# A change to a kernel

A Trainium2 kernel in raw Bass. Each change is traced through the code before it is run; then its result is given, and at the end why.

## The inputs

From the reference program:

~~~python
D_MODEL = 1024
BATCH = 1
SEQ = 1024
DEPTH = 1
DEC_BATCH = 8
DEC_SEQ = 1
PAST_LEN = 8192
PAGE_SIZE = 128
EPS = 1e-6
D_S5 = D_MODEL // 2
S5_GROUP_CH = 16
S5_GROUPS = D_S5 // S5_GROUP_CH
S5_STATE = 64
D_LRU = D_MODEL // 2
LRU_HEADS = 8
LRU_BW = D_LRU // LRU_HEADS
CONV_W = 4
LRU_C = 8.0
PEER_HEADS = 8
PEER_DQ = 256
PEER_DK = PEER_DQ // 2
N_KEYS = 128
N_EXPERTS = N_KEYS * N_KEYS
PEER_TOPK = 16
PEER_BLOCK = 128
D_IN = D_S5 + 2 * D_LRU + 2 * D_MODEL
SPLITS = (D_S5, D_S5 + D_LRU, D_S5 + 2 * D_LRU, D_S5 + 2 * D_LRU + D_MODEL)
kernel_name = "hybrid_s5_rglru_peer_step"
~~~

The reference program's inputs, by name, type and shape:

~~~text
x_prompt: float32 [1, 1024, 1024]
x_sample: float32 [8, 1, 1024]
state_s5_re: float32 [1, 8, 32, 64]
state_s5_im: float32 [1, 8, 32, 64]
state_lru_h: float32 [1, 8, 512]
state_conv: float32 [1, 8, 3, 512]
w_in: float32 [1, 1024, 3584]
s5_lam_re: float32 [1, 32, 64]
s5_lam_im: float32 [1, 32, 64]
s5_log_dt: float32 [1, 32]
s5_b_re: float32 [1, 32, 64, 16]
s5_b_im: float32 [1, 32, 64, 16]
s5_c_re: float32 [1, 32, 16, 64]
s5_c_im: float32 [1, 32, 16, 64]
s5_d: float32 [1, 512]
s5_w_glu: float32 [1, 512, 512]
s5_b_glu: float32 [1, 512]
conv_w: float32 [1, 4, 512]
conv_b: float32 [1, 512]
lru_w_a: float32 [1, 8, 64, 64]
lru_b_a: float32 [1, 8, 64]
lru_w_x: float32 [1, 8, 64, 64]
lru_b_x: float32 [1, 8, 64]
lru_lam: float32 [1, 8, 64]
w_proj_a: float32 [1, 512, 1024]
w_proj_b: float32 [1, 512, 1024]
w_out: float32 [1, 1024, 1024]
norm_mix: float32 [1, 1024]
norm_ffn: float32 [1, 1024]
peer_w_q: float32 [1, 1024, 2048]
peer_keys: float32 [1, 8, 2, 128, 128]
peer_u: float32 [1, 16384, 1024]
peer_v: float32 [1, 16384, 1024]
norm_final: float32 [1024]
~~~

## The kernel

This version passes the check below. Parts that the changes do not touch are left out, as marked.

~~~python
from contextlib import ExitStack
import numpy as np
import concourse.bass as bass
from concourse import mybir
F32 = mybir.dt.float32
U32 = mybir.dt.uint32
I32 = mybir.dt.int32
ALU = mybir.AluOpType
ACT = mybir.ActivationFunctionType
AX = mybir.AxisListType.X
P = 128
D = 1024
KT = D // P
SEQ = 1024
NS = 8
TOK = SEQ + NS
TILES = SEQ // P
C = 256
CH = SEQ // C
N = C + NS
SEG = 64
EPS = 1e-6
DB = 512
QT = DB // P
SJ = 16
CONV = 4
HEADS = 8
TOPK = 16
NKEY = 128
RING = 4
SLOTS = 28 + 4 + 8 + 8 + 16
# ... lines 32 to 38 stand in the diff
BH = TOPK // PAIR
OWN = 4 * BH
OLD = BC - OWN
# ... lines 42 to 48 stand in the diff
SA = PAIR * (SB_AT + 1)
U_U, U_XL, U_YL, U_GATE, U_GA, U_GB, U_GLU, U_MIX, U_OUT, U_Q, UNITS = 0, 4, 8, 12, 20, 28, 36, 40, 48, 56, 72
EVACS = 56
U_MIX0, U_OUT0, U_Q0, U_MIX1, U_OUT1, U_Q1, UNITS0 = 36, 44, 52, 56, 64, 72, 88
SLOTS0 = UNITS0 - 4
TRUNK = 28
EVACS0 = 56
LAST_FIRST = (6, 7, 0, 1, 2, 3, 4, 5)
AT_GATE, AT_GLU, AT_MIX, AT_OUT, AT_X2, AT_TR, AT_PROJ, AT_Q = 20, 51, 53, 62, 71, 74, 75, 81
SECOND_AT = 10
TRUNK_W = [("w_in", m) for m in range(28)] + [("w_glu", m) for m in range(4)]
# ... lines 60 to 68 stand in the diff
    return WEIGHTS[l] if c else WEIGHTS0[l]
def home(c, l):
    kept = RESIDENT if c else HOMES
    return HOMES.index(weight(c, l)) if weight(c, l) in kept else None
RINGED = [[l for l in range(SLOTS if c else SLOTS0) if home(c, l) is None] for c in range(CH)]
# ... lines 74 to 158 left out
def columns(c):
    return C if c < CH - 1 else N
# ... lines 161 to 180 left out
    def take(self, *dims, dt=F32):
        n = int(np.prod(dims))
        v = self.tensor[:, self.at:self.at + n]
        self.at += n
        if dt != F32:
            v = v.bitcast(dt)
        if len(dims) == 2:
            v = v.rearrange("p (a b) -> p a b", a=dims[0])
        elif len(dims) == 3:
            v = v.rearrange("p (a b c) -> p a b c", a=dims[0], b=dims[1])
        return v
def build(nc, i_, o_):
    with ExitStack() as ctx:
        ARENA = 56784
        arena = ctx.enter_context(nc.sbuf_tensor("arena", [P, ARENA], F32))
        psum = ctx.enter_context(nc.psum_tensor("psum", [P, 8, 512], F32))
        hn_dram = nc.dram_tensor("hn_scratch", (NS, D), F32, kind="Internal").ap()
# ... lines 198 to 200 left out
        T = Arena(arena)
        cosT = T.take(SJ, SEG)
        sinT = T.take(SJ, SEG)
        s5_at = T.at
        rc = T.take(2, C)
        rs = T.take(2, C)
        rv = T.take(2, C)
        hb = [T.take(2, 2, 2 * SEG + 1) for _ in range(2)]
# ... lines 209 to 215 stand in the diff
        ga = T.take(KT, N)
        gb_at = T.at
        gb = T.take(KT, N)
        us_at = T.at
        uS = T.take(QT, N)
        xl = Arena(arena, gb_at).take(QT, N + CONV - 1)
        xc = T.take(QT, N)
        gy = T.take(QT, N)
        lru_at = T.at
        rT = T.take(QT, N)
        yS = T.take(QT, N)
        tok_at = T.at
        iT = T.take(QT, N)
        sT = T.take(QT, N)
        x_tok = Arena(arena, tok_at).take(2, D)
        assert tok_at + 2 * D <= T.at
        hn1 = yS.rearrange("p a b -> p (a b)")[:, 0:D]
        hns = rT.rearrange("p a b -> p (a b)")[:, 0:D]
        q_at = Arena(arena, us_at)
        qT = q_at.take(2, N)
        sS8 = q_at.take(2, NKEY)
        kb = gy.rearrange("p a b -> p (a b)")[:, 0:8 * NKEY].rearrange("p (b h n) -> p b h n", b=2, n=NKEY)
        assert q_at.at <= us_at + QT * N
        ring = T.take(RING, D)
        rstd = rT.rearrange("p a b -> p (a b)")[:, 0:N]
        ident = T.take(P)
        ones = T.take(1).to_broadcast([P, P])
        bd = T.take(QT, 2, HP)
        ident2 = T.take(HP)
# ... lines 245 to 251 left out
        carr = T.take(2, SJ)
        mid = T.take(2, 2)
        midt = [T.take(2, 2) for _ in range(2)]
        lcar = T.take(QT)
        cSmp = T.take(QT, NS)
        sconv = T.take(QT, CONV - 1, NS)
        slru = T.take(QT, NS)
        dum = T.take(NS)
        convb, dskip, bglu = prm[:, 0:4], prm[:, 4:8], prm[:, 8:12]
        sp2n = T.take(QT)
        bgate, lam, sp2 = prm[:, 12:20], prm[:, 20:24], prm[:, 24:28]
        hbias = prm[:, 8:20]
        convw = prm[:, 28:40]
        convw3 = T.take(QT)
        S = Arena(arena, s5_at)
        lre, lim, ldt, th = (S.take(SJ) for _ in range(4))
        e0, e1, e2, e3, e4, e5 = (S.take(SJ) for _ in range(6))
        fre, fim = S.take(SJ), S.take(SJ)
        ei = S.take(SJ, dt=I32)
        TA, TB = SEG // 8, 8
        NT = TA + TB + 1
# ... lines 273 to 275 left out
        q2 = S.take(SJ, NT)
        sc = S.take(2, SJ, NT)
        assert S.at <= s5_end
        W = Arena(arena, T.at)
        ztmp = W.take(QT, 6)
        braw = W.take(2, SJ, 16)
        craw = cT[:, 2:4]
        bp = [W.take(2, SJ, 32) for _ in range(2)]
# ... lines 284 to 289 stand in the diff
        R = Arena(arena, T.at)
        uvring = R.take(UV, 2 * D)
        hn = [R.take(D) for _ in range(2)]
        acc = [R.take(D) for _ in range(2)]
        rows_ = uvring.rearrange("p a b -> p (a b)")
# ... lines 295 to 301 stand in the diff
        idxn = R.take(2 * HEADS, TOPK, dt=U32)
        gn = R.take(2 * HEADS, TOPK)
        dots_ = R.take(DOTS, PAIR)
        ac = R.take(DOTS, PAIR)
        wt = R.take(DOTS, PAIR)
        ss2, rt2 = R.take(1), R.take(1)
# ... lines 308 to 315 left out
        kb0 = xc.rearrange("p a b -> p (a b)")[:, QT * N - 4 * NKEY:QT * N].rearrange("p (h s n) -> p h s n", h=2, s=2)
        sS = xc.rearrange("p a b -> p (a b)")[:, 0:4 * NKEY].rearrange("p (a b) -> p a b", a=4)
        nfs = hT_all[:, 0:D]
# ... lines 319 to 338 left out
        const_ok = sem("const_ok")
# ... lines 340 to 346 left out
        wt_ok, kt_ok, s5_ok = sem("wt_ok"), sem("kt_ok"), sem("s5_ok")
# ... lines 348 to 383 left out
        u_used = sem("u_used")
# ... lines 385 to 401 left out
        YB = [psum[:, 4, :], psum[:, 5, :]]
        OUTB = [PB, YB, SB]
        MIXB = [SB, YB]
        GLUB = SB + YB
        PV = psum[:, 6:8, :]
        PVf = PV.rearrange("p a b -> p (a b)")
# ... lines 408 to 413 left out
        def flat(v):
            return v.rearrange("p a b -> p (a b)")
        raw = flat(gb)[:, 0:KT * C].rearrange("p (a b) -> p a b", a=KT)
# ... lines 417 to 522 left out
        def _(pool):
            pool.memset(ident, 0.0).then_inc(cz, 1)
            pool.memset(ones[:, 0:1], 1.0).then_inc(const_ok, 1)
            pool.memset(halo, 0.0).then_inc(halo_ok, 1)
            pool.wait_ge(cz, 1)
            pool.affine_select(out=ident, in_=ident, compare_op=ALU.not_equal, fill=1.0, base=0,
# ... lines 529 to 535 stand in the diff
                                             (iota, [[1, 16]], 0, 0), (mk, [[-16, NS]], 0, 1)):
                pool.iota(out, pattern, base=base, channel_multiplier=mult,
                          allow_small_or_imprecise_dtypes=True).then_inc(const_ok, 1)
            def gather(r, column):
                pool.indirect_dma_start(uvring[:, r], None, i_["uv"],
                                        bass.IndirectOffsetOnAxis(column, 0)).then_inc(uv_in[r], 16)
# ... lines 542 to 552 left out
            def gathers(c, first, last):
                for i in range(first, last):
# ... lines 555 to 558 left out
                    if c == 0 and MIX_AT <= i * 2 * D < LATER_AT:
                        m = 2 * i - MIX_AT // D
                        pool.wait_ge(unit, U_MIX1 + LAST_FIRST.index(m + 1) + 1)
                    elif c == 0 and i * 2 * D == LATER_AT:
                        pool.wait_ge(unit, U_OUT1 + 2)
                    gather_to(place(c, i), flat(idxn)[:, i:i + 1])
# ... lines 565 to 573 left out
        def _(act):
            def af(out, in_, f, **kw):
                return nc.scalar.activation(out, in_, f, **kw)
            def norm_squares(c, n, half):
# ... lines 578 to 580 left out
                ks = slice(KT // 2 * half, KT // 2 * half + KT // 2)
# ... lines 582 to 585 left out
            def weigh(c, b):
                r = b % DOTS
# ... lines 588 to 590 left out
                for k in range(PAIR):
                    i = PAIR * b + k
                    ins = af(wt[:, r, k:k + 1], ac[:, r, k:k + 1], ACT.Copy, scale=flat(gn)[:, i:i + 1])
# ... lines 594 to 597 left out
                for k in range(PAIR):
                    if not on_dve(SLOT * c + PAIR * b + k):
                        ins = af(dg[:, PAIR * (b % 2) + k], ident2, ACT.Copy, scale=wt[:, r, k:k + 1])
                ins.then_inc(dg_ok, 1)
            def weigh_last():
                c, b, i = CH - 1, BC - 1, SLOT - PAIR
                r = b % DOTS
# ... lines 605 to 607 left out
                af(wt[:, r, 0:1], ac[:, r, 0:1], ACT.Copy, scale=flat(gn)[:, i:i + 1])
                act.drain()
                act.wait_ge(v_pe, pe_slots(c, i - PAIR))
                af(dg[:, PAIR * (b % 2)], ident2, ACT.Copy, scale=wt[:, r, 0:1]).then_inc(dg_ok, 1)
# ... lines 612 to 614 left out
                af(wt[:, r, 1:2], ac[:, r, 1:2], ACT.Copy, scale=flat(gn)[:, i + 1:i + 2]).then_inc(w_ok, 1)
                af(rt2, ones[:, 0:1], ACT.Sqrt)
            def batches(c, lo, hi, prev):
                for s in range(lo, hi):
# ... lines 619 to 627 left out
                    elif stage == 4 and (fc, t) == (CH - 1, 1):
                        rows = o_["y_prompt"][fc * C + t * P:fc * C + t * P + P, :]
                        for half in range(2):
                            cols = slice(512 * half, 512 * half + 512)
                            act.wait_ge(yo_ok, 2 * CH + half)
                            act.dma_start(rows[:, cols], acc[t][:, cols]).then_inc(y_out[t], 16)
# ... lines 634 to 636 left out
                    if s == SECOND_AT:
# ... lines 638 to 640 left out
                        af(acc[1], x_tok[:, 0], ACT.Copy)
                        af(hn[1], hn1, ACT.Copy).then_inc(second_ok, 1)
# ... lines 643 to 647 left out
            def sample():
                act.wait_ge(turn_ok, 1)
                for h in range(0, HEADS, PAIR):
# ... lines 651 to 653 left out
                    for k in range(PAIR):
                        af(wS[:, h + k:h + k + 1], acS[:, h + k:h + k + 1], ACT.Copy, scale=gS[:, h + k:h + k + 1])
                    act.drain()
                    for k in range(PAIR):
                        af(w8[:, h + k], mk2, ACT.Copy, scale=wS[:, h + k:h + k + 1]).then_inc(w8_ok, 1)
# ... lines 659 to 664 left out
            def z(c, q, last, upto):
# ... lines 666 to 669 left out
                ins = af(parities(yS[:, q, 0:C]), halves(YB[q % 2][:, 0:C]), ACT.Gelu_apprx_tanh)
                if last:
                    ins = af(yS[:, q, C:N], YB[q % 2][:, C:N], ACT.Gelu_apprx_tanh)
# ... lines 673 to 682 left out
            def first_lists(upto):
                def query(u, h, s, dst):
                    act.wait_ge(unit, u + 1)
                    af(dst, PB[s][:, 0:dst.shape[1]], ACT.Copy).then_inc(evac, 1)
                def scores(n, lists_, src):
                    act.wait_ge(s_mm, n + 1)
                    at = 0
                    if n < HEADS:
                        if n == 0:
                            act.wait_ge(root_ok, 1)
                        af(flat(sS[:, 0:2]), src[:, 0:2 * NKEY], ACT.Copy, scale=ss[:, 0:1])
                        at = 2
                    if lists_ > at:
                        af(flat(sS[:, at:lists_]), src[:, at * NKEY:lists_ * NKEY], ACT.Copy)
# ... lines 697 to 703 left out
                def columns_of(n, t, banks):
                    act.wait_ge(tr_ok, n + 1)
                    af(gb[:, :, P * t:P * t + P], banks.rearrange("p a (k b) -> p (a k) b", b=P), ACT.Copy)
                    act.drain()
                    act.sem_inc(tr_ev, 1)
                def glu(q, n, cols):
                    act.wait_ge(glu_mm, n + 1)
                    af(rT[:, q, cols], GLUB[q][:, 0:P], ACT.Tanh, scale=0.5, bias=bglu[:, q:q + 1]).then_inc(glu_ev, 1)
                for q in range(QT):
                    glu(q, q, slice(0, P))
                square_sum(0, 0, P, uvring[:, 0, 0:D])
                act.sem_inc(sq2_ok, 1)
                act.wait_ge(tr_ok, 1)
                for k in range(KT // 2):
                    af(gb[:, k, 0:P], x2T[:, P * k:P * k + P], ACT.Copy, scale=nffnT[:, k:k + 1])
                act.drain()
                act.sem_inc(tr_ev, 1)
                for q in range(QT):
                    glu(q, QT + q, slice(P, C))
                root(0, 0)
                for h in range(2):
# ... lines 725 to 728 left out
                    scores(h, 2, PV[:, h])
# ... lines 730 to 732 left out
                square_sum(0, 1, P, flat(ga)[:, D:2 * D])
# ... lines 734 to 737 left out
                for h in range(2, HEADS):
# ... lines 739 to 749 left out
                    scores(h, 4, YB[h % 2])
# ... lines 751 to 757 left out
                scores(HEADS, 4, YB[0])
# ... lines 759 to 761 left out
            def chunk(c, last):
                n = N if last else C
# ... lines 764 to 770 left out
                for q in range(QT):
# ... lines 772 to 777 left out
                    ins = af(halves(uS[:, q, 0:C]), parities(PB[q % 2][:, 0:C]), ACT.Copy)
                    if last:
                        ins = af(uS[:, q, C:N], PB[q % 2][:, C:N], ACT.Copy)
# ... lines 781 to 784 left out
                if last:
                    act.drain()
                    for r in range(4):
                        rows = slice(32 * r, 32 * r + 32)
                        af(uDiag[rows, :, NS * r:NS * r + NS], uS[rows, :, C:N], ACT.Copy).then_inc(smp_in, 1)
                act.wait_ge(halo_ok, c + 1)
                af(xl[:, :, 0:CONV - 1], halo, ACT.Copy)
                for q in range(QT):
                    upto(at_in(U_XL + q) + 1)
                    act.wait_ge(unit, units(c) + U_XL + q + 1)
                    af(xl[:, q, CONV - 1:CONV - 1 + n], PB[q % 2][:, 0:n], ACT.Copy).then_inc(evac, 1)
                for q in range(QT):
# ... lines 797 to 799 left out
                    act.wait_ge(unit, units(c) + U_YL + q + 1)
                    af(gy[:, q, 0:n], PB[q % 2][:, 0:n], ACT.Gelu_apprx_tanh).then_inc(evac, 1)
                    if first and q == 0:
                        act.wait_ge(bt_mm, 1)
                        for k, bank in enumerate(SB + YB):
# ... lines 805 to 816 stand in the diff
                    act.drain()
                    for q in range(QT):
                        af(rT[:, q, 0:n], rT[:, q, 0:n], ACT.Exp, scale=sp2n[:, q:q + 1], bias=sp2n[:, q:q + 1])
                def mixing_gate(m):
                    u = ga_unit(c, m)
                    act.wait_ge(unit, units(c) + u + 1)
# ... lines 823 to 825 left out
                    af(dst, PB[u % 2][:, 0:n], ACT.Tanh, scale=0.5).then_inc(evac, 1)
                for q in range(QT):
# ... lines 828 to 830 left out
                    for s, dst in ((0, rT), (1, iT)):
                        u = gate_unit(c, q, s)
                        act.wait_ge(unit, units(c) + u + 1)
                        af(dst[:, q, 0:n], PB[u % 2][:, 0:n], ACT.Tanh, scale=0.5,
# ... lines 835 to 860 left out
                for q in range(QT):
                    act.wait_ge(unit, units(c) + U_GLU + q + 1)
                    af(rT[:, q, 0:n], PB[q % 2][:, 0:n], ACT.Tanh, scale=0.5, bias=bglu[:, q:q + 1]).then_inc(evac, 1)
                upto(AT_X2)
                for t, rn, r0 in rows_of(last):
                    square_sum(c, t, rn, flat(gb)[:, 0:D])
# ... lines 867 to 876 left out
                for t, banks in ((0, psum[:, 2:4]), (1, psum[:, 4:6])):
                    af(gb[:, :, P * t:P * t + P], banks.rearrange("p a (k b) -> p (a k) b", b=P), ACT.Copy)
                if last:
                    af(gb[:, :, C:N], psum[:, 0, 0:KT * NS].rearrange("p (k b) -> p k b", b=NS), ACT.Copy)
                act.drain()
                act.sem_inc(tr_ev, 1)
                for h in range(HEADS):
                    for s in range(2):
# ... lines 885 to 890 left out
                        af(qT[:, s, 0:n], PB[s][:, 0:n], ACT.Copy).then_inc(evac, 1)
# ... lines 892 to 896 left out
                    af(flat(sS), YB[h % 2], ACT.Copy)
                    if last:
                        if h:
                            act.wait_ge(s8_out, 16 * h)
                        af(flat(sS8[0:NS]), SB[h % 2][0:NS, 0:2 * NKEY], ACT.Copy)
                    act.drain()
                    act.sem_inc(s_ev, 1)
                    if last:
                        act.dma_start(s8_dram[:, h, :], flat(sS8[0:NS])).then_inc(s8_out, 16)
# ... lines 906 to 908 left out
                if last:
                    act.wait_ge(s8_out, 16 * HEADS)
                    act.dma_start(flat(sS[0:NS * HEADS, 0:2]), s8_dram.rearrange("t h k -> (t h) k")).then_inc(s8_in, 16)
# ... lines 912 to 915 left out
            for k in range(KT):
                af(raw[:, k], hT[0][:, k], ACT.Copy, scale=nmix[:, k:k + 1]).then_inc(raw_in, 1)
# ... lines 918 to 921 left out
            act.wait_ge(const_ok, CONSTS)
# ... lines 923 to 934 left out
        def _(dve):
            V = nc.vector
            def tt(out, a, b, op):
                return V.tensor_tensor(out, a, b, op)
            def ts(out, a, s1, s2=None, op0=ALU.mult, op1=ALU.add):
                if s2 is None:
                    return V.tensor_scalar(out, a, s1, None, op0)
                return V.tensor_scalar(out, a, s1, s2, op0, op1)
            def stt(out, a, s1, b, op0=ALU.mult, op1=ALU.add):
                return V.scalar_tensor_tensor(out=out, in0=a, scalar=s1, in1=b, op0=op0, op1=op1)
# ... lines 945 to 948 left out
            def norm_mean(c, n):
                dve.wait_ge(ss_ok, c + 1)
                ts(rstd[:, 0:n], SB[0][:, 0:n], 1.0 / D, EPS).then_inc(ms_ok, 1)
# ... lines 952 to 955 left out
            def norm_scale(c, n, ks):
                for k in ks:
                    stt(hT[c][:, k, 0:n], hT[c][:, k, 0:n], nmix[:, k:k + 1], rstd[:, 0:n], ALU.mult, ALU.mult).then_inc(hT_ok, 1)
# ... lines 959 to 963 left out
            chain(
                lambda: ts(e0, ldt, -87.0, 88.0, ALU.max, ALU.min),
                lambda: ts(e1, e0, 1.4426950408889634, MAGIC, ALU.mult, ALU.add),
                lambda: ts(e1, e1, MAGIC, None, ALU.subtract),
                lambda: V.scalar_tensor_tensor(out=e2, in0=e1, scalar=-LN2H, in1=e0, op0=ALU.mult, op1=ALU.add),
                lambda: V.scalar_tensor_tensor(out=e2, in0=e1, scalar=-LN2L, in1=e2, op0=ALU.mult, op1=ALU.add),
                lambda: ts(e3, e2, 1.0 / 5040),
            )
            for coef in (1.0 / 720, 1.0 / 120, 1.0 / 24, 1.0 / 6, 0.5, 1.0):
                chain(lambda: stt(e3, e3, coef, e2, ALU.add, ALU.mult))
            chain(lambda: ts(e3, e3, 1.0, None, ALU.add))
            norm_mean(0, C)
            chain(
                lambda: ts(e1, e1, 127.0, 8388608.0, ALU.add, ALU.mult),
# ... lines 978 to 981 left out
                lambda: ts(e0, e0, -0.5),
                lambda: ts(hbias, hbias, 0.5),
            )
            def first_units(q):
                dve.wait_ge(unit, U_U + q + 1)
                tt(halves(uS[:, q, 0:C]), parities(PB[q % 2][:, 0:C]), parities(rstd[:, 0:C]), ALU.mult).then_inc(raw_ok, 1)
# ... lines 988 to 991 left out
            dve.wait_ge(const_ok, CONSTS)
            zl = [ztmp[:, :, k] for k in range(6)]
            chain(
                lambda: ts(zl[2], lam, -1.0),
                lambda: tt(zl[3], lam, zl[2], ALU.min),
                lambda: V.tensor_copy(zl[0], zl[3]),
                lambda: ts(zl[5], zl[2], 0.0, None, ALU.max),
# ... lines 999 to 1005 left out
            chain(
                lambda: ts(e2, th, 4097.0),
# ... lines 1008 to 1012 left out
                lambda: tt(q2, q0, q1, ALU.add),
                lambda: ts(q2, q2, 1.0 / 6.283185307179586, MAGIC),
                lambda: ts(q2, q2, MAGIC, None, ALU.subtract),
                lambda: V.scalar_tensor_tensor(out=q0, in0=q2, scalar=-C1, in1=q0, op0=ALU.mult, op1=ALU.add),
                lambda: V.scalar_tensor_tensor(out=q0, in0=q2, scalar=-C2, in1=q0, op0=ALU.mult, op1=ALU.add),
                lambda: V.scalar_tensor_tensor(out=q0, in0=q2, scalar=-C3, in1=q0, op0=ALU.mult, op1=ALU.add),
                lambda: tt(q0, q0, q1, ALU.add),
                lambda: ts(q1, q0, 1.5707963267948966, None, ALU.add),
                lambda: ts(q2, q1, 3.1415925, -6.283185307179586, ALU.is_gt, ALU.mult),
                lambda: tt(q1, q1, q2, ALU.add),
                lambda: ts(q0, q0, -3.1415925, 3.1415925, ALU.max, ALU.min),
                lambda: ts(q1, q1, -3.1415925, 3.1415925, ALU.max, ALU.min),
# ... lines 1025 to 1027 left out
            chain(
                lambda: ts(zl[2], zl[1], 2.0, None, ALU.add),
# ... lines 1030 to 1032 left out
                lambda: ts(zl[4], zl[3], 1.0 / 15),
            )
            for m in (13, 11, 9, 7, 5, 3):
                chain(lambda: stt(zl[4], zl[4], 1.0 / m, zl[3], ALU.add, ALU.mult))
            chain(
                lambda: stt(zl[4], zl[4], 1.0, zl[2], ALU.add, ALU.mult),
                lambda: stt(zl[4], zl[4], 2.0, zl[5], ALU.mult, ALU.add),
                lambda: ts(sp2, zl[4], 2.0),
                lambda: ts(sp2n, zl[4], -4.0),
                lambda: ts(e2, e1, 1.0, None, ALU.add),
                lambda: V.reciprocal(e2, e2),
                lambda: ts(mag, e2, 2.0, -1.0),
# ... lines 1045 to 1047 left out
            chain(
# ... lines 1049 to 1055 left out
                lambda: ts(e5, a_re, 1.0, None, ALU.subtract),
# ... lines 1057 to 1074 left out
            ts(craw[:, 1], craw[:, 1], -1.0)
            for dst, fr, fi in ((bp[0], gre, gim), (bp[1], fre, fim)):
                for part, (x, y, op) in enumerate(((0, 1, ALU.subtract), (1, 0, ALU.add))):
# ... lines 1078 to 1080 left out
                    for g2 in range(2):
                        r = slice(64 * g2, 64 * g2 + 64)
# ... lines 1083 to 1085 left out
            for half in range(SJ // HJ):
                js = slice(HJ * half, HJ * half + HJ)
# ... lines 1088 to 1094 left out
                    tt(b4[1], small(p2, 0), small(p3, 1), ALU.mult)
                    dve.drain()
                    tt(dst[:, js], big, big2, op)
                    dve.drain()
            tt(ident2, ident[:, 0:HP], ident[:, HP:P], ALU.add)
# ... lines 1100 to 1105 stand in the diff
                for part, (x, y, op) in enumerate(((0, 1, ALU.add), (1, 0, ALU.subtract))):
                    tt(c0, over(a_re, 32), craw[:, x], ALU.mult)
                    tt(c1, over(a_im, 32), craw[:, y], ALU.mult)
                    dve.drain()
                    tt(cT[:, part], c0, c1, op)
# ... lines 1111 to 1117 stand in the diff
                w = [flat(v)[:, 128 * k:128 * k + 128].rearrange("p (a b) -> p a b", b=NS) for v in (rc, rs) for k in range(2)]
                dve.wait_ge(y_mm, SJ // 2 * (c + 1))
                dve.wait_ge(smp_mm, 1)
                for k, (a, x) in enumerate(((a_re, 0), (a_im, 1), (a_im, 0), (a_re, 1))):
                    tt(w[k], over(a, NS), s0[:, x], ALU.mult)
# ... lines 1123 to 1126 left out
                tt(flat(hS.rearrange("p a b c -> p (a b) c")), flat(s0.rearrange("p a b c -> p (a b) c")),
                   SB[0][:, 0:2 * SJ * NS], ALU.add)
            def sample_conv():
                for q in range(QT):
                    for k in range(CONV - 1):
                        if k == 0:
                            ts(cSmp[:, q], sconv[:, q, 0], convw[:, q:q + 1], convb[:, q:q + 1])
                        else:
                            stt(cSmp[:, q], sconv[:, q, k], convw[:, 4 * k + q:4 * k + q + 1], cSmp[:, q])
                        dve.drain()
            def conv(c, q, last):
                n = N if last else C
                dve.wait_ge(evac, evacs(c) + U_XL + q + 1)
                ts(xc[:, q, 0:C], xl[:, q, 0:C], convw[:, q:q + 1], convb[:, q:q + 1])
                dve.drain()
                for k in range(1, CONV):
                    w = convw[:, 4 * k + q:4 * k + q + 1] if k < CONV - 1 else convw3[:, q:q + 1]
                    stt(xc[:, q, 0:C], xl[:, q, k:k + C], w, xc[:, q, 0:C])
                    dve.drain()
                if last:
                    stt(xc[:, q, C:N], xl[:, q, 3 + C:3 + N], convw3[:, q:q + 1], cSmp[:, q])
                    dve.drain()
                dve.sem_inc(conv_ok, 1)
            def s5(c, jp):
                js = slice(2 * jp, 2 * jp + 2)
                bu = psum[:, 2:4, 0:C].rearrange("p j (a t) -> p j a t", t=SEG)
                h = hb[jp % 2]
                by4 = [v.rearrange("p j (a t) -> p j a t", t=SEG) for v in (rc, rs, rv)]
                by2 = [v.rearrange("p j (a s t) -> p j a s t", a=2, s=2) for v in (rc, rs, rv)]
                cos4, sin4 = [v[:, js].unsqueeze(2).to_broadcast([P, 2, 4, SEG]) for v in (cosT, sinT)]
                cosE, sinE = [v[:, js, SEG - 1].unsqueeze(2).to_broadcast([P, 2, 2]) for v in (cosT, sinT)]
                rc2, rs2, rv2 = [[v[:, :, 2 * SEG * k:2 * SEG * k + 2 * SEG] for k in range(2)] for v in (rc, rs, rv)]
# ... lines 1159 to 1166 left out
                def scan(k, part, jj, start):
                    j = 2 * jp + jj
                    v = by2[2][:, jj, part, k]
                    V.tensor_tensor_scan(v, mag2[:, j:j + 1].to_broadcast([P, SEG]), v, start, ALU.mult, ALU.add)
# ... lines 1171 to 1174 left out
                end = by2[2][:, :, :, 0, SEG - 1]
# ... lines 1176 to 1192 left out
                tt(h[:, 0, :, 1:2 * SEG + 1], rc2[0], rs2[1], ALU.subtract)
                tt(h[:, 1, :, 1:2 * SEG + 1], rc2[1], rs2[0], ALU.add)
                dve.drain()
                V.tensor_copy(carr[:, :, js], h[:, :, :, 2 * SEG])
# ... lines 1197 to 1199 left out
            def lru(c, q, last):
                n = N if last else C
# ... lines 1202 to 1204 left out
                stt(i, i, 1.0, xc[:, q, 0:n], ALU.add, ALU.mult)
                stt(s, r, 1.0, s, ALU.add, ALU.mult)
                dve.drain()
                yield
                stt(i, i, 0.5, s, ALU.mult, ALU.mult)
                dve.drain()
                V.tensor_tensor_scan(h[:, 0:C], r[:, 0:C], i[:, 0:C], lcar[:, q:q + 1], ALU.mult, ALU.add)
                if last:
                    tt(dum, r[:, C:N], slru[:, q], ALU.mult)
                    dve.drain()
                    tt(h[:, C:N], dum, i[:, C:N], ALU.add)
                dve.drain()
                V.tensor_copy(lcar[:, q:q + 1], h[:, C - 1:C])
                if last:
                    V.tensor_copy(slru[:, q], h[:, C:N])
# ... lines 1220 to 1223 left out
            def topk(n, rows, tiles, weights, experts):
# ... lines 1225 to 1229 left out
                best, rest = slice(0, 8), slice(8, 16)
# ... lines 1231 to 1265 left out
                ts(A[:, :, 0], PO, 4, None, ALU.logical_shift_right)
                ts(A[:, :, 1], PO, 15, None, ALU.bitwise_and)
# ... lines 1268 to 1299 left out
            def mean_square(c, t):
                dve.wait_ge(sum_ok, 2 * c + t + 2)
                ts(ss2, ss2, 1.0 / D, EPS).then_inc(fm_ok, 1)
            def scale_y(c, t):
# ... lines 1304 to 1312 left out
                for cols in [slice(0, D)] if (c, t) != (CH - 1, 1) else [slice(0, 512), slice(512, D)]:
                    stt(acc[t][:, cols], acc[t][:, cols], rt2[:, 0:1], weights[:, cols], ALU.mult, ALU.mult).then_inc(yo_ok, 1)
            def dots(c, b):
                for k in range(PAIR):
# ... lines 1317 to 1320 left out
                    V.tensor_tensor_reduce(out=u, in0=u, in1=hn[i // (SLOT // 2)], scale=1.0, scalar=0.0, op0=ALU.mult,
                                           op1=ALU.add, accum_out=dots_[:, b % DOTS, k:k + 1]).then_inc(u_used, 1)
            def row(c, b):
                i = PAIR * b + PAIR - 1
                if on_dve(SLOT * c + i) and (c, b) != (CH - 1, BC - 1):
# ... lines 1326 to 1328 left out
                    stt(acc[t], uvring[:, place(c, i) % UV, D:2 * D], wt[:, b % DOTS, PAIR - 1:PAIR], acc[t]).then_inc(v_dve, 1)
# ... lines 1330 to 1375 left out
            def sample_mean():
                dve.wait_ge(sums_ok, 1)
                ts(ss[0:NS, 0:1], ss[0:NS, 0:1], 1.0 / D, EPS).then_inc(fms_ok, 1)
            def sample_scale():
# ... lines 1380 to 1383 left out
                stt(x_tok[0:NS, 1], x_tok[0:NS, 1], ss[0:NS, 1:2], nfs[0:NS], ALU.mult, ALU.mult).then_inc(yos_ok, 1)
            def mix(c, m, u, cols, bank):
# ... lines 1386 to 1391 left out
                stt(hT[c][:, m, cols], A, 0.5, B2, ALU.mult, ALU.add).then_inc(mix_ok, 1)
            def residual(t, rn, banks):
                for half in range(2):
                    v = x2_at[t][0:rn, 512 * half:512 * half + 512]
                    stt(v, banks[half][0:rn], 0.5, v, ALU.mult, ALU.add).then_inc(x2_ok, 1)
            def first_lists(upto):
# ... lines 1398 to 1407 left out
                def scale(n, t):
                    dve.wait_ge(nf_ok, n + 1)
                    stt(hn_at[t], x2_at[t], ss[:, t:t + 1], PBf, ALU.mult, ALU.mult).then_inc(hn_ok, 1)
                def gated(q, n, cols, done):
                    dve.wait_ge(glu_ev, n + 1)
                    stt(uS[:, q, cols], rT[:, q, cols], 1.0, yS[:, q, cols], ALU.add, ALU.mult).then_inc(done, 1)
# ... lines 1414 to 1450 left out
                scale(1, 1)
# ... lines 1452 to 1470 left out
            def chunk(c, last):
                n = N if last else C
# ... lines 1473 to 1484 left out
                for n_piece, kind in enumerate(TRUNK_DVE):
# ... lines 1486 to 1490 left out
                    elif not first:
                        conv(c, convs, last)
                        convs += 1
                        if convs == QT:
                            if last:
                                V.tensor_copy(hsmp, xl[:, :, 3 + C:3 + N])
# ... lines 1497 to 1503 left out
                for q in range(QT):
                    dve.wait_ge(evac, evacs(c) + U_GLU + q + 1)
                    stt(uS[:, q, 0:n], rT[:, q, 0:n], 1.0, yS[:, q, 0:n], ALU.add, ALU.mult).then_inc(a_ok, 1)
                for m in range(KT):
                    upto(at_mix(m) + 1)
                    mix(c, m, units(c) + U_MIX + m, slice(0, n), MIXB[m % 2])
# ... lines 1510 to 1516 left out
                for t, rn, r0 in rows_of(last):
                    ts(ss[0:rn, t:t + 1], ss[0:rn, t:t + 1], 1.0 / D, EPS)
# ... lines 1519 to 1526 left out
                for t, rn, r0 in rows_of(last):
                    stt(hn_at[t][0:rn], x2_at[t][0:rn], ss[0:rn, t:t + 1], PBf[0:rn], ALU.mult, ALU.mult).then_inc(hn_ok, 1)
# ... lines 1529 to 1565 left out
        def _(pe):
            mm = nc.tensor.matmul
            def norm_sum(c, n):
                for k in range(KT):
                    if k % (KT // 2) == 0:
                        pe.wait_ge(sq_ok, 2 * c + 1 + k // (KT // 2))
                    ins = mm(SB[0][:, 0:n], ones, ga[:, k, 0:n], start=(k == 0), stop=(k == KT - 1))
# ... lines 1573 to 1581 left out
            def project(c, u, l, rhs, k, n):
# ... lines 1583 to 1586 left out
                for t in range(k):
# ... lines 1588 to 1591 left out
                    ins = mm(PB[u % 2][:, 0:n], w[:, P * t:P * t + P], rhs[:, t, 0:n], start=(t == 0), stop=(t == k - 1))
                ins.then_inc(unit, 1)
            def s5_in(c, jp):
# ... lines 1595 to 1600 left out
                for part in range(2):
                    for r in range(2):
                        for j in (2 * jp, 2 * jp + 1):
                            o = 32 * (j % 4)
                            ins = mm(SB[j % 2][:, 2 * SEG * part:2 * SEG * part + 2 * SEG], wT[o:o + 32, QT * (2 * r + part) + q],
                                     uS[o:o + 32, q, 2 * SEG * r:2 * SEG * r + 2 * SEG], start=(r == 0), stop=(r == 1))
                ins.then_inc(bu_ok, 1)
            def s5_out(c, jp, n):
                q = jp // 2
# ... lines 1610 to 1619 stand in the diff
                        for j in (2 * jp, 2 * jp + 1):
                            o = 32 * (j % 4)
                            mm(YB[q % 2][o:o + 32, C:N], cT[:, part, j], s0[:, part, j], start=False, stop=False)
                    for r in range(2):
                        for jj in range(2):
                            j = 2 * jp + jj
                            o = 32 * (j % 4)
                            ins = mm(YB[q % 2][o:o + 32, 2 * SEG * r:2 * SEG * r + 2 * SEG], cT[:, 2 * r + part, j],
                                     hb[jp % 2][:, part, jj, r:r + 2 * SEG], start=False, stop=(part == 1 and r == 1))
# ... lines 1629 to 1641 left out
            def tables():
                pe.wait_ge(bp_ok, 1)
                pe.wait_ge(const_ok, CONSTS)
                for k, bank in enumerate(SB + YB):
                    for j in range(SJ):
                        o = 32 * (j % 4)
                        ins = mm(bank[o:o + 32, P * (j // 4):P * (j // 4) + P], bp[k // 2][:, k % 2, j], ident, start=True, stop=True)
                ins.then_inc(bt_mm, 1)
                for j in range(SJ):
                    o, at = 32 * (j % 4), 32 * (j // 4)
                    for part in range(2):
                        ins = mm(PV[o:o + 32, 0, at:at + 32], bp[1][:, part, j], craw[:, part, j],
                                 start=(part == 0), stop=(part == 1))
                ins.then_inc(bt_mm, 1)
            def row_everywhere(dst, row, done):
                for k in range(KT):
                    ins = mm(dst[:, P * k:P * k + P], row[:, k:k + 1].to_broadcast([P, P]), ident, start=True, stop=True)
# ... lines 1659 to 1669 left out
            def values(c, b):
# ... lines 1671 to 1673 left out
                for k in range(PAIR):
                    i = PAIR * b + k
                    if not on_dve(SLOT * c + i):
                        last = i - i % (SLOT // 2) + SLOT // 2
                        for half in range(2):
                            at = D + 512 * half
                            for r, o in zip((0, HP), TURNED[half]):
                                ins = mm(PV[o:o + HP, half], dg[r:r + HP, PAIR * (b % 2) + k],
                                         uvring[r:r + HP, place(c, i) % UV, at:at + 512],
# ... lines 1683 to 1692 left out
            def turn_lists():
                rows = slice(0, NS * HEADS)
                pe.wait_ge(i8_ok, 1)
                for k, lists_ in enumerate((spread_i, spread_g)):
                    ins = mm(SB[0][:, HEADS * k:HEADS * k + HEADS], lists_[rows].rearrange("p a b -> p (a b)"), head_of[rows],
                             start=True, stop=True)
                ins.then_inc(turn_mm, 1)
            def sample():
                for h in range(HEADS):
                    pe.wait_ge(w8_ok, h + 1)
                    for half in range(2):
                        at = D + 512 * half
                        ins = mm(PS[0:NS, half], w8[:, h], uvring[:, sample_place(h) % UV, at:at + 512],
                                 start=(h == 0), stop=(h == HEADS - 1))
                    ins.then_inc(vs_pe, 1)
            def transposes(t, rn, dst):
                for k in range(KT):
                    ins = nc.tensor.transpose(dst(k), hn_at[t][0:rn, P * k:P * k + P], ident[0:rn, 0:rn])
                return ins
            def mix(c, l, banks, cols):
                w = slot(c, l)
                n = cols.stop - cols.start
                for side, src in ((1, gy), (0, uS)):
                    for t in range(QT):
                        ins = mm(banks[side][:, 0:n], w[:, 512 * side + P * t:512 * side + P * t + P],
                                 src[:, t, cols], start=(t == 0), stop=(t == QT - 1))
                ins.then_inc(unit, 1)
            def out(c, l, k, rows):
                w = slot(c, l)
                for t, rn, r0 in rows:
                    for half in range(2):
                        ins = mm(OUTB[t][half][0:rn], hT[c][:, k, r0:r0 + rn], w[:, 512 * half:512 * half + 512],
                                 start=(k == 0), stop=(k == KT - 1))
                ins.then_inc(unit, 1)
            def first_lists(upto):
                def query(u, s, cols, evicted):
                    w = slot(0, u - 4)
                    pe.wait_ge(evac, evicted)
                    n = cols.stop - cols.start
                    for t in range(KT):
                        ins = mm(PB[s][:, 0:n], w[:, P * t:P * t + P], gb[:, t, cols], start=(t == 0), stop=(t == KT - 1))
                    ins.then_inc(unit, 1)
                early, late = slice(0, P), slice(P, C)
                def glu(q, cols):
                    w = slot(0, TRUNK + q)
                    for t in range(QT):
                        ins = mm(GLUB[q][:, 0:P], w[:, P * t:P * t + P], yS[:, t, cols], start=(t == 0), stop=(t == QT - 1))
# ... lines 1740 to 1757 left out
                for k in range(KT):
                    ins = nc.tensor.transpose(x2T[:, P * k:P * k + P], x2_at[0][:, P * k:P * k + P], ident)
# ... lines 1760 to 1765 left out
                for h in range(2):
# ... lines 1767 to 1769 left out
                    for s in range(2):
                        ins = mm(PV[:, h, NKEY * s:NKEY * s + NKEY], qT0[:, s], kb0[:, h, s], start=True, stop=True)
# ... lines 1772 to 1777 left out
                for i, k in enumerate(LAST_FIRST):
                    pe.wait_ge(mix_ok, KT + i + 1)
                    w = slot(0, U_OUT0 - 4 + k)
                    for half in range(2):
                        ins = mm(PB[half], hT[0][:, k, late], w[:, 512 * half:512 * half + 512], start=(i == 0), stop=(i == KT - 1))
# ... lines 1783 to 1923 left out
            pe.wait_ge(const_ok, CONSTS)
# ... lines 1925 to 1963 left out
    ins = {
        "xT": x_columns, "x_tok": x, "w_in": w_in, "w_glu": tiles(a["s5_w_glu"][0]),
        "w_ab": np.concatenate([tiles(a["w_proj_a"][0]), tiles(a["w_proj_b"][0])], axis=2),
        "w_out": a["w_out"][0].reshape(KT, P, D),
        "lam_re": states(a["s5_lam_re"][0]), "lam_im": states(a["s5_lam_im"][0]),
        "log_dt": a["s5_log_dt"][0].reshape(SJ, 2).T,
# ... lines 1970 to 1980 left out
    ins = {f"in_{k}": np.ascontiguousarray(v) for k, v in ins.items()}
# ... lines 1982 to 1998 left out
~~~

## The check

Each version is built for the chip and then run in the instruction-level simulator with its race detector on. The run must end, and the outputs must be finite and agree with the reference within bounds. A version can fail by a data race, a semaphore race, a deadlock, NaN or inf, wrong values, a read of memory that it has not written, or a refusal by the build. The simulator fills memory that was never written with NaN and refuses most reads of bytes that still belong to an earlier tile.

## Change 1, to the kernel above

~~~diff
--- before.py
+++ after.py
@@ -32,7 +32,7 @@
 NEG = -3.0e38
 HP = P // 2
 TURNED = ((0, HP), (HP, 0))
-CONSTS = 11
+CONSTS = 10
 PAIR = 2
 BT = HEADS * TOPK // PAIR
 BC = 2 * BT
@@ -42,7 +42,7 @@
 OWN0 = 48
 SLOT = 2 * HEADS * TOPK
 UV = 9
-DOTS = 8
+DOTS = 6
 SB_AT = 114
 RANK_AT = OWN + 4
 TURN_AT = RANK_AT + 8
@@ -60,9 +60,9 @@
 MIX_W, OUT_W, QUERY_W = [[(name, m) for m in range(n)] for name, n in (("w_ab", 8), ("w_out", 8), ("w_q", 16))]
 WEIGHTS0 = TRUNK_W + MIX_W + OUT_W + QUERY_W[0:4] + MIX_W + OUT_W + QUERY_W[4:16] + QUERY_W[0:4]
 WEIGHTS = TRUNK_W + MIX_W + OUT_W + QUERY_W
-RESIDENT = (("w_out", 2), ("w_out", 3), ("w_out", 4), ("w_out", 5))
-PARKED = (("w_out", 0), ("w_out", 1))
-LATER = (("w_out", 6), ("w_out", 7))
+RESIDENT = (("w_out", 1), ("w_out", 2), ("w_out", 3), ("w_out", 4), ("w_out", 5))
+PARKED = (("w_out", 0), ("w_out", 6))
+LATER = (("w_out", 7),)
 GLU_W = tuple(("w_glu", m) for m in range(4))
 HOMES = RESIDENT + PARKED + LATER + GLU_W + tuple(MIX_W)
 def weight(c, l):
@@ -209,7 +209,7 @@
         s5_end = T.at
         wT = T.take(4 * QT, P)
         cT = T.take(4, SJ, 32)
-        kT = T.take(2 * QT, P)
+        kT = T.take(2 * QT, 32)
         s0 = T.take(2, SJ, NS)
         hT_all = T.take(KT * N)
         hT = [hT_all[:, 0:KT * columns(c)].rearrange("p (a b) -> p a b", a=KT) for c in range(CH)]
@@ -284,6 +284,7 @@
         b0, b1 = W.take(SJ, 16), W.take(SJ, 16)
         c0, c1 = W.take(SJ, 32), W.take(SJ, 32)
         gre, gim = W.take(SJ), W.take(SJ)
+        ident32 = W.take(32)
         HJ = SJ // 2
         big, big2 = W.take(HJ, SEG), W.take(HJ, SEG)
         assert W.at <= T.at + UV * 2 * D
@@ -295,7 +296,7 @@
         GLU_AT, MIX_AT, LATER_AT = 6 * D, 8 * D, 16 * D
         assert W.at <= T.at + GLU_AT and LATER_AT + 2 * D <= UV * 2 * D
         homes = [R.take(D) for _ in RESIDENT] + [acc[1], hn[1]] \
-            + [rows_[:, LATER_AT + D * k:LATER_AT + D * k + D] for k in range(2)] \
+            + [rows_[:, LATER_AT + D * k:LATER_AT + D * k + D] for k in range(len(LATER))] \
             + [rows_[:, GLU_AT + DB * k:GLU_AT + DB * k + DB] for k in range(QT)] \
             + [rows_[:, MIX_AT + D * k:MIX_AT + D * k + D] for k in range(KT)]
         dg = R.take(2 * PAIR, HP)
@@ -529,7 +530,6 @@
                                pattern=[[-1, P]], channel_multiplier=1).then_inc(const_ok, 1)
             pool.memset(bp[0], 0.0).then_inc(const_ok, 1)
             pool.memset(bp[1], 0.0).then_inc(const_ok, 1)
-            pool.memset(kT, 0.0).then_inc(const_ok, 1)
             pool.memset(uDiag, 0.0).then_inc(const_ok, 1)
             for out, pattern, base, mult in ((tau[:, 0:TA], [[2 * TB, TA]], 0, 0), (tau[:, TA:TA + TB], [[2, TB]], 2, 0),
                                              (tau[:, TA + TB:NT], [[1, 1]], 1, 0),
@@ -805,12 +805,7 @@
                             ins = af(flat(wT[:, QT * k:QT * k + QT]), bank, ACT.Copy)
                         ins.then_inc(wt_ok, 1)
                         act.wait_ge(bt_mm, 2)
-                        for k in range(4):
-                            r = slice(32 * k, 32 * k + 32)
-                            af(kT[r, 0:QT, r], PV[r, 0, 0:P].rearrange("p (q b) -> p q b", b=32), ACT.Copy)
-                        for q2 in range(QT):
-                            ins = af(kT[:, QT + q2], ident, ACT.Copy, scale=dskip[:, q2:q2 + 1])
-                        ins.then_inc(kt_ok, 1)
+                        af(flat(kT[:, 0:QT]), PV[:, 0, 0:P], ACT.Copy).then_inc(kt_ok, 1)
                 def decay(q):
                     af(sT[:, q, 0:n], rT[:, q, 0:n], ACT.Tanh, scale=sp2[:, q:q + 1], bias=sp2[:, q:q + 1])
                 def decay_powers():
@@ -1100,6 +1095,7 @@
             ts(mk2, mk, 0.0, None, ALU.is_ge)
             ts(mk, mk, 16.0, None, ALU.is_lt)
             dve.drain()
+            tt(ident32, ident2[:, 0:32], ident2[:, 32:HP], ALU.add)
             tt(mk2, mk2, mk, ALU.mult)
             dve.drain()
             def c_tables():
@@ -1111,7 +1107,8 @@
                     dve.drain()
                 dve.wait_ge(kt_ok, 1)
                 for q in range(QT):
-                    stt(kT[:, q], ident, dskip[:, q:q + 1], kT[:, q])
+                    ts(kT[:, QT + q], ident32, dskip[:, q:q + 1])
+                    stt(kT[:, q], ident32, dskip[:, q:q + 1], kT[:, q])
                 dve.drain()
                 dve.sem_inc(s5_ok, 1)
             def sample_states(c):
@@ -1610,10 +1607,10 @@
                 if jp % 2 == 0:
                     if q >= 2:
                         pe.wait_ge(z_ok, QT * c + q - 1)
-                    mm(YB[q % 2][:, 0:2 * SEG], kT[:, q], uS[:, q, 0:2 * SEG], start=True, stop=False)
-                    mm(YB[q % 2][:, 2 * SEG:C], kT[:, QT + q], uS[:, q, 2 * SEG:C], start=False, stop=False)
-                    if n > C:
-                        mm(YB[q % 2][:, C:N], kT[:, q], uS[:, q, C:N], start=False, stop=False)
+                    for k, cols in ((0, slice(0, 2 * SEG)), (QT, slice(2 * SEG, C))) + (((0, slice(C, N)),) if n > C else ()):
+                        for o in range(0, P, 32):
+                            mm(YB[q % 2][o:o + 32, cols], kT[o:o + 32, k + q], uS[o:o + 32, q, cols],
+                               start=cols.start == 0, stop=False)
                 pe.wait_ge(h_ok, SJ // 2 * c + jp + 1)
                 for part in range(2):
                     if n > C:
~~~

### Trace

1. Hunks in order.
   - CONSTS goes 11 to 10 and DOTS goes 8 to 6.
   - Residents gain w_out 1. Parked becomes w_out 0 and 6, and LATER becomes w_out 7 alone.
   - kT shrinks from [8,128] to [8,32].
   - `ident32` joins arena W.
   - The `homes` row count follows LATER.
   - Pool loses the kT memset.
   - ACT's kT fill becomes one copy from PV.
   - DVE builds ident32 and both kT halves.
   - PE's three skip matmuls become four 32-row tiles per column range in YB.

2. Does const_ok still reach its waits? Before, it took ones 1, affine_select 1, bp[0], bp[1], kT and uDiag 4, and iotas 5 (three tau pieces, iota, mk), in all 11. After, it is 10 = CONSTS. Each wait still means every setup write has finished. The removed increment belonged to kT alone, and nothing was waited on inside that line.

3. Is every kT byte written before it is read? `tables` writes PV[o:o+32, 0, at:at+32] with o = 32*(j%4), at = 32*(j//4). For j=0 this is rows 0-31, columns 0-31; j=6 gives rows 64-95, columns 32-63; j=15 gives rows 96-127, columns 96-127. All 128x128 is covered. The copy after `act.wait_ge(bt_mm, 2)` takes PV[:,0,0:128] into flat(kT[:,0:4]), 4*32 = 128 elements, contiguous. kT[:,4..7] is written by `ts(kT[:, QT + q], ident32, ...)`. Both precede drain and s5_ok on DVE. The memset existed for off-diagonal zeros, and the narrow table has no such elements.

4. Is ident32 right and ready? ident2 = ident[:,0:64]+ident[:,64:128], a one at p mod 64. It is written before the two mk operations and the drain. `tt(ident32, ident2[:, 0:32], ident2[:, 32:HP])` follows that drain, so the same-engine read is separated. The result has a one at p mod 32. Another drain follows it before c_tables. Operands start at partition 0, so no differing quadrants arise.

5. Does ident32 stay intact, and does W fit? W before big is 24+512+2048+512+1024+32 = 4152, so ident32 lies at 4152-4183. With big and big2 the printed total is 5208, below 6D = 6144; no W takes are hidden within this stretch. Its bytes fall in uv row 2. The printed first-list square sum writes row 0 only. Gathers into row 2 need lists that DVE makes later, after the tables.

6. Are the new products the same? Old kT[:,q] was block diagonal, so output rows o..o+31 used only input rows o..o+31. The new call `kT[o:o+32, k + q]` against `uS[o:o+32, q, cols]` gives that block. k=0 serves columns 0-127 and 256-263; k=QT serves columns 128-255, skip only, as before. K=32, M=32, N=128 or 8 are legal sizes.

7. Do the PSUM flags hold? For columns starting at 0, each of four quadrants gets start=True once, clearing the bank's bits in that quadrant. Columns 128-255 and 256-263 then find clear bits and overwrite. The Trainium skill's PSUM page gives this zero region as bank by written quadrants. s5_out's later products all use start=False and accumulate. In chunks 0-2 columns C:N are untouched and unread.

8. Can row tiles collide? The PSUM page measures the error for different row tiles writing one bank and quadrant. Here row tile o writes only quadrant o: 0→0, 32→32, 64→64, 96→96. A return to quadrant 0 for the next range comes from row tile 0 again. The following cT product uses all 128 rows. Matmuls complete in program order by the tensor page. No two distinct small row tiles meet in one quadrant.

9. Do the weight homes match? HOMES is residents 1-5, then 0, 6, then 7, four glu and eight mix. The list is five R tiles, acc[1], hn[1], one row piece, four and eight. So w_out 0 is in acc[1], 6 in hn[1], 7 at 16D. The gather to row 8 waits for U_OUT1+2, after 6 and 7 under LAST_FIRST; that covers 7. Use of acc[1] and hn[1] now ends at the third unit of the second pass (6,7,0) rather than the fourth, so a wait sufficient for old 0 and 1 is sufficient here. That wait is in left-out lines.

10. Does the ring shift break? All w_out tiles had homes in chunk 0 and still do, so RINGED[0] is unchanged at 48. Later chunks go 60 to 59, no longer a multiple of RING=4. The slot formula is left out; the printed list is derived from home(), so its length follows.

11. Space: residents add 1024 words, kT saves 8*96 = 768, and the three DOTS rings save 3*2*2 = 12. Net growth is 244 words, 976 bytes. The full total cannot be formed, since takes are left out.

12. Is DOTS=6 enough? Within a chunk, b and b+6 share a row. With UV=9 rows and two per batch, a gather reusing a row follows the use nine slots back, about five batches, which leaves six as a plausible distance. At the boundary BC = 2*64 = 128, and 128 % 6 = 2, whereas 128 % 8 = 0. Batch 126 uses row 0, 127 uses row 1, and the next chunk's batch 0 uses row 0 again: distance two. Does something order ACT's read of dots_ row 0 before DVE's write? The next chunk's first dots also needs topk lists, which DVE forms from scores that ACT releases by `act.sem_inc(s_ev, 1)` in its own order, with old batches before them by upto. The exact positions and the waits of dots and weigh are left out. The question stays open; no printed line shows a race.

13. Forecast: the kT rewrite, tiles, flags and counts hold on the printed lines. The riskiest access is dots_ row reuse across a chunk boundary, whose closing waits are unseen; the s_ev path is the likely closure. Space is the second risk. A pass is expected, with a data race on dots_ or wt as the main alternative.

Verdict before the run: it passes the check (chance of passing: 66 in 100).

### Result

The version failed with a data race.

~~~text
RaceCondition: Single-core race (core 0)
WRITE(arena) without proper synchronization with prior op READ(arena) which is Activation instruction #849, but this WRITE is only synchronized with Activation instructions through #837.
Prior Instruction I-6372 : ACT Activation wait:S[u_used]>=254 out=[dt.float32@arena_set+56577:[[56784, 128], [1, 2]]] in=[dt.float32@arena_set+56565:[[56784, 128], [1, 2]], 0, 1, 0] func=ActivationFunctionType.Gelu_apprx_tanh 
Current Instruction I-12822 : DVE TENSOR_TENSOR_REDUCE wait:S[uv_in4]>=464 out=[dt.float32@arena_set+36341:[[56784, 128], [1, 1024]], dt.float32@arena_set+56565:[[56784, 128], [1, 1]]] in=[dt.float32@arena_set+36341:[[56784, 128], [1, 1024]], dt.float32@arena_set+46581:[[56784, 128], [1, 1024]], 0, 1] isa_opcode=174 verify=True op_name=TENSOR_TENSOR_REDUCE rd1_en=True subdim=0 shape=CustomDveShape.TTSS imm2=0.0 row=1 perf_max=0 stateful=False 
~~~

## Trying a fix

Step 12 left this reuse open. DVE #I-12822 writes dots_ row 0 (56565) for chunk 1 batch 0, while ACT #849, waiting for `u_used` 254, reads that row for chunk 0 batch 126. `DOTS = 6` does not divide `BC`; counting batches across chunks restores distance six.

~~~diff
--- before.py
+++ after.py
@@ -585,5 +585,5 @@
                 af(rstd[:, 0:n], rstd[:, 0:n], ACT.Sqrt).then_inc(rt_ok, 1)
             def weigh(c, b):
-                r = b % DOTS
+                r = (BC * c + b) % DOTS
                 act.wait_ge(u_used, SLOT * c + PAIR * (b + 1))
                 af(ac[:, r], dots_[:, r], ACT.Gelu_apprx_tanh)
@@ -1317,5 +1317,5 @@
                     u = uvring[:, at % UV, 0:D]
                     V.tensor_tensor_reduce(out=u, in0=u, in1=hn[i // (SLOT // 2)], scale=1.0, scalar=0.0, op0=ALU.mult,
-                                           op1=ALU.add, accum_out=dots_[:, b % DOTS, k:k + 1]).then_inc(u_used, 1)
+                                           op1=ALU.add, accum_out=dots_[:, (BC * c + b) % DOTS, k:k + 1]).then_inc(u_used, 1)
             def row(c, b):
                 i = PAIR * b + PAIR - 1
@@ -1324,5 +1324,5 @@
                     dve.drain()
                     dve.wait_ge(w_ok, dve_slots(c, i) + 1)
-                    stt(acc[t], uvring[:, place(c, i) % UV, D:2 * D], wt[:, b % DOTS, PAIR - 1:PAIR], acc[t]).then_inc(v_dve, 1)
+                    stt(acc[t], uvring[:, place(c, i) % UV, D:2 * D], wt[:, (BC * c + b) % DOTS, PAIR - 1:PAIR], acc[t]).then_inc(v_dve, 1)
             def batches(c, lo, hi, prev):
                 for s in range(lo, hi):
~~~

Chunk 1 batch 0 takes row 2, last used by batch 122; row reuse stays six batches apart, which the nine-row gather ring likely orders. Space and counts are unchanged. Chunk 3 starts at 384, a multiple of 6, so `weigh_last` and any left-out reader of the last batch still agree. A left-out `b % DOTS` in chunks 1 or 2, or a later fault hidden so far in parked weights or ring positions, is the remaining risk. A pass is expected. Chance of passing: 80 in 100.

The patched version passed the check.

The run confirms that six batches between uses of a row are ordered, at the boundary too; the patched version was not run on a chip. The patch cures the fault and gives up nothing of the change. That the nine-row gather ring supplies the order was a guess at left-out lines. `weigh_last` keeps `r = b % DOTS`, right only because 384 % 6 = 0; a depth that does not divide 384 would need the same mending there.

## Why change 1 failed

The rule comes from the code and the message: a row may be rewritten only after its last ACT reader is known to have finished. Before the change `DOTS = 8` divided 128, so the restart of `b` did no harm: row 0 had last been used by batch 120, eight batches before the next chunk's first.

A chip could be harmed too: the Trainium skill's architecture page says that engines run in parallel, ordered only by semaphores. If DVE runs ahead, batch 126 is weighted with a wrong dot product.

The trace in hindsight. Step 12 reached the exact row and distance, "distance two", then leaned on "with old batches before them by upto" and the `s_ev` path. That ordering was assumed. The printed constants gave reason to doubt it: `OWN = 4 * BH` is 32 and `OLD = BC - OWN` is 96, and the names suggest that most of a chunk's batches are left for the following chunk's work. Old batches may therefore remain for ACT after it has released scores for the new lists; the lines that would show this are left out.

`dots` increments `u_used` for ACT, which orders ACT's read after DVE's write. It does not order DVE's next write after that read.

Step 13 then called the path "the likely closure" and forecast a pass, giving the found collision too little weight. Step 12's estimate that six is enough within a chunk was sound, and the patched version rests on it, but it did not cover an index that restarts. The recounts in steps 2, 3, 5, 10 and 11 hold, as do the tile arguments in steps 6 to 8. No second fault showed.

To carry over. When the depth of a ring indexed by a per-chunk counter changes, take the batch count modulo the new depth and check the reuse distance across the chunk boundary. A semaphore from writer to reader does not protect the reader from the next write.
